# A change to a kernel

A Trainium2 kernel in raw Bass for eight cores. Each change is traced through the code before it is run; then its result is given, and at the end why.

## The inputs

From the reference program:

~~~python
D_MODEL = 2048
BATCH = 2
SEQ = 4096
DEPTH = 1
CHUNK = 64
D_LRU = 1024
LRU_HEADS = 16
LRU_HEAD_DIM = D_LRU // LRU_HEADS
LRU_CONV = 4
LRU_C = 8.0
D_SC = 1024
SC_CONV = 3
D_FF = 5632
FFN_CONV = 3
N_BRANCH = 2
EPS = 1e-6
IN_COLS = 2 * D_LRU + 3 * D_SC + N_BRANCH * D_MODEL
kernel_name = "hybrid_rglru_shortconv_convffn_block"
def setup_inputs(seed: int = 0) -> dict:
    key = jax.random.key(seed)
    ks = jax.random.split(key, 20)
    f32 = jnp.float32
    nrm = lambda k, shp, fan: jax.random.normal(k, shp, f32) * (fan ** -0.5)
    a0 = jax.random.uniform(ks[9], (D_LRU,), f32, 0.9, 0.999)
    return {
        "x": jax.random.normal(ks[0], (BATCH, SEQ, D_MODEL), f32),
        "g_mix": 1.0 + 0.02 * jax.random.normal(ks[1], (D_MODEL,), f32),
        "w_in": nrm(ks[2], (D_MODEL, IN_COLS), D_MODEL),
        "lru_conv_w": nrm(ks[3], (LRU_CONV, D_LRU), LRU_CONV),
        "lru_conv_b": 0.01 * jax.random.normal(ks[4], (D_LRU,), f32),
        "lru_wa": nrm(ks[5], (LRU_HEADS, LRU_HEAD_DIM, LRU_HEAD_DIM), LRU_HEAD_DIM),
        "lru_ba": 0.01 * jax.random.normal(ks[6], (D_LRU,), f32),
        "lru_wx": nrm(ks[7], (LRU_HEADS, LRU_HEAD_DIM, LRU_HEAD_DIM), LRU_HEAD_DIM),
        "lru_bx": 0.01 * jax.random.normal(ks[8], (D_LRU,), f32),
        "lru_lambda": jnp.log(a0) - jnp.log1p(-a0),
        "lru_w_out": nrm(ks[10], (D_LRU, D_MODEL), D_LRU),
        "sc_conv_w": nrm(ks[11], (SC_CONV, D_SC), SC_CONV),
        "sc_w_out": nrm(ks[12], (D_SC, D_MODEL), D_SC),
        "w_o": nrm(ks[13], (D_MODEL, D_MODEL), D_MODEL),
        "g_ffn": 1.0 + 0.02 * jax.random.normal(ks[14], (D_MODEL,), f32),
        "ffn_w_up": nrm(ks[15], (D_MODEL, 2 * D_FF), D_MODEL),
        "ffn_conv_w": nrm(ks[16], (FFN_CONV, 2 * D_FF), FFN_CONV),
        "ffn_w_down": nrm(ks[17], (D_FF, D_MODEL), D_FF),
        "g_final": 1.0 + 0.02 * jax.random.normal(ks[18], (D_MODEL,), f32),
    }
~~~

## The kernel

This version passes the check below. Parts that the changes do not touch are left out, as marked.

~~~python
import numpy as np
from contextlib import ExitStack
import concourse.bass as bass
import concourse.mybir as mybir
from concourse.bass_utils import run_bass_kernel_spmd
F32 = mybir.dt.float32
BF16 = mybir.dt.bfloat16
U8 = mybir.dt.uint8
AF = mybir.ActivationFunctionType
ALU = mybir.AluOpType
D = 2048
KC = 16
NWIN = 3
WM = 1028
W = 1026
HALO = 2
NG = 3
GW = 342
# ... lines 19 to 25 left out
SLAB = 8192
# ... lines 27 to 34 left out
NPAR = P_G1 + 16
NU = 32
NPRE = 24
SC = [("sc", c, p, t) for c in range(8) for p in "cvb" for t in range(3)]
NSTART = 5
# ... lines 40 to 46 stand in the diff
        plan[i][1].append(rest.pop(0))
        if i in (2, 4, 8, 10, 12, 13, 16, 18, 20, 21):
            plan[i][1].append(rest.pop(0))
    assert not rest
    for w in (1, 2):
        plan[8 * w - 2][1].append(("rs", w, 0))
        plan[8 * w - 2][2].append(("rs", w, 1))
    for c in range(8):
        plan[NPRE - 1 + c][2].append(("lg", c, 0))
        plan[NPRE + c][0].append(("lg", c, 1))
# ... lines 57 to 63 stand in the diff
        for p in PLAN[i][s]:
            if p[0] == "sc" and p[2:] == ("b", 0):
                if place == (s if s == 0 or ("sc", p[1], "v", 2) not in PLAN[i][1] else 2):
                    return p[1]
    return None
def piece_bank(p):
    return 6 + PIECE_NO[p] % 2
def evac_count(p):
    if p[0] == "sc":
        return p[2], 3 * p[1] + p[3] + 1
    return p[0], (2 if p[0] == "rs" else 3) * p[1] + p[2] + 1
# ... lines 75 to 88 left out
def result_order():
    order = [(("st0",), ()), (("bc0",), ())]
    def piece(p):
        last = ()
        if p[0] == "sc" and p[3] == 2 and sc_slab(p)[1] == 128:
            last = (sc_slab(p)[0],)
        if p[0] == "lg" and p[2] == 2:
            last = (("in", p[1]),)
        return (p, last)
# ... lines 98 to 105 stand in the diff
        order.append((("gx", i), ()))
        order += [piece(p) for p in PLAN[i][1]]
        if i + 2 < NU:
            order.append((("lx", i + 2), ()))
        order += [piece(p) for p in PLAN[i][2]]
    for j in range(16):
        for br in range(2):
            order.append((("ig", j, br), (("in", 20 + j),) if br == 1 else ()))
            order.append((("op", j, br), (("oc", j // 2),) if j % 2 == 1 and br == 1 else ()))
# ... lines 115 to 138 left out
RESULTS = result_order()
RESULT_NO = {key: n + 1 for n, (key, _) in enumerate(RESULTS)}
# ... lines 141 to 149 left out
def build_program():
    nc = bass.Bass("TRN2", target_bir_lowering=False)
    xw = nc.dram_tensor("xw", [NWIN * 1024, D], F32, kind="ExternalInput").ap()
    xpT_d = nc.dram_tensor("xpT", [NWIN, 128, KC, 1024], F32, kind="ExternalInput").ap()
# ... lines 154 to 160 left out
    gwa_d = nc.dram_tensor("gwa", [128, 8 * 128], F32, kind="ExternalInput").ap()
    gwx_d = nc.dram_tensor("gwx", [128, 8 * 128], F32, kind="ExternalInput").ap()
# ... lines 163 to 165 left out
    with ExitStack() as es:
# ... lines 167 to 169 left out
        def at(name, shape, dt, off):
            return nc.alloc_sbuf_tensor_at(name, shape, dt, offset=off)
        R_A = base0
        R_Z = R_A + 32896
        R_Y = R_Z + 16416
        R_C = R_Y + 16416
        R_D = R_C + 32832
        O_XT, O_RS, O_DG, O_SC = 34880, 43072, 47168, 49216
        D_SIZE = 57472
        R_E = R_D + D_SIZE
# ... lines 180 to 183 left out
        xT = at("xT", [128, 24, 1024], BF16, R_Y)
# ... lines 185 to 189 left out
        xcb = at("xcb", [128, 1024], BF16, R_D + 32832)
        xt = at("xt", [128, D], F32, R_D + O_XT)
        gg = [at("gg%d" % i, [128, W], F32, R_D + O_XT + 4128 * i) for i in range(2)]
        RS = at("RS", [128, 1024], F32, R_D + O_RS)
        wdg = at("wdg", [128, 4, 128], F32, R_D + O_DG)
        sb_c = at("sb_c", [128, WM], F32, R_D + O_SC)
        sb_cv = at("sb_cv", [128, WM], F32, R_D + O_SC + 4128)
        hs = [at("hs%d" % i, [128, W], F32, R_D + O_SC + 4128 * i) for i in range(2)]
        xm_off = [R_D + 4128 * k for k in range(8)] + [R_D + O_SC + 4128 * k for k in range(2)]
        xm_off += [R_Z + 4128 * k for k in range(3)] + [R_E + 3 * SLAB + 8256 + 4128 * k for k in range(3)]
        xm = [at("xm%d" % k, [128, WM], F32, xm_off[k]) for k in range(KC)]
# ... lines 201 to 207 stand in the diff
        h2T = at("h2T", [128, NG, KC, GW], BF16, R_C)
        o = R_D
        sgl = at("sgl", [128, W], F32, o + 16512)
        tm1 = at("tm1", [128, W], F32, o + 20640)
        xs = [at("xs%d" % i, [128, GW], F32, o + i * 1376) for i in range(8)]
        sq = [at("sq%d" % i, [128, GW], F32, o + (8 + i) * 1376) for i in range(2)]
        sacc = [at("sacc%d" % i, [128, 384], F32, o + O_RS + i * 1536) for i in range(2)]
        dg = at("dg", [128, 3, 128], F32, o + O_DG)
        wox = [at("wox%d" % i, [128, SLAB // 2], BF16, o + 24800 + i * SLAB) for i in range(2)]
# ... lines 217 to 225 left out
        gwa = at("gwa_s", [128, 8, 128], BF16, o); o += 2048
        gwx = at("gwx_s", [128, 8, 128], BF16, o); o += 2048
        sm = at("small", [128, 128], F32, o); o += 512
# ... lines 229 to 232 left out
        ps = nc.alloc_psum_tensor("ps", [128, 8, 512], F32)
        def sem(name):
            return es.enter_context(nc.semaphore(name))
        par_in, gw_in, identf_in = sem("par_in"), sem("gw_in"), sem("identf_in")
        slab_in = [sem("slab_in%d" % i) for i in range(NSLOT)]
# ... lines 238 to 244 stand in the diff
        stored = [sem("stored%d" % i) for i in range(TB)]
        result, xT_free = sem("result"), sem("xT_free")
# ... lines 247 to 252 stand in the diff
        gg_out = sem("gg_out")
        scc_out, sca_init = sem("scc_out"), sem("sca_init")
        sig_done = sem("sig_done")
        sq_done, rms_done = sem("sq_done"), sem("rms_done")
# ... lines 257 to 262 stand in the diff
        tap_done, xcb_done, ix_done, u_done, scan_done = sem("tap_done"), sem("xcb_done"), sem("ix_done"), sem("u_done"), sem("scan_done")
        hh_done, state_done, halo_done = sem("hh_done"), sem("state_done"), sem("halo_done")
        ylg_done = sem("ylg_done")
        cv_done, sct_done, z_done = sem("cv_done"), sem("sct_done"), sem("z_done")
        tm_done, pm_done, merged_done = sem("tm_done"), sem("pm_done"), sem("merged_done")
        wo_added, sacc_done, rs2_done, dg_done, h2_done = sem("wo_added"), sem("sacc_done"), sem("rs2_done"), sem("dg_done"), sem("h2_done")
        utap_done, gated_done, dn_added = sem("utap_done"), sem("gated_done"), sem("dn_added")
        fin_added, frs_done, fdg_done, fin_done = sem("fin_added"), sem("frs_done"), sem("fdg_done"), sem("fin_done")
        facc_done = sem("facc_done")
        evac = {"c": scc_out, "v": cv_done, "b": z_done, "rs": rs_out, "lg": gg_out}
        def colp(c0):
            return par[:, c0:c0 + 1]
        def ps3(b0):
            return ps[:, b0:b0 + 3, 0:GW]
        def v3(t_ap):
            return t_ap.rearrange("p (g n) -> p g n", g=NG)
        def v2(t_ap):
# ... lines 280 to 285 stand in the diff
            s = m // 2
            t = slab[SLOT[SLAB_NO[("wo", s)]]] if s < NSLOT else wox[s - NSLOT]
            return t[:, :].rearrange("p (k n) -> p k n", k=16), (m % 2) * 128
        def dn_pair(n):
            return 2 * ((3 + n) % 4)
        def tensor_program(pe):
# ... lines 292 to 301 left out
            def stats(a, b0, nb):
                for b in range(nb):
                    last = pe.matmul(ps[:, b0, b:b + 1], lhsT=a[:, b * 128:(b + 1) * 128], rhs=onesf[:, 0:1], start=True, stop=True)
                last.then_inc(result, 1)
            def spread(b0, nb):
                pe.matmul(ps[:, b0, 0:nb * 128], lhsT=onesf[:, :], rhs=dg[:, 0:nb, :], start=True, stop=True).then_inc(result, 1)
# ... lines 308 to 311 left out
            def piece(p):
                n, bk = PIECE_NO[p], piece_bank(p)
                if n >= 2:
                    name, cnt = evac_count(PIECES[n - 2])
                    pe.wait_ge(evac[name], cnt)
                if p[0] == "rs":
                    pe.wait_ge(wdg_done, 8 * p[1] + 4 * p[2] + 4)
                    pe.matmul(ps[:, bk, :], lhsT=onesf[:, :], rhs=wdg[:, :, :], start=True, stop=True).then_inc(result, 1)
                    return
                if p[0] == "sc":
                    key, w0 = sc_slab(p)
                    c0, c1 = sc_cols(p)
                else:
                    key, w0 = ("in", p[1]), 128
                    c0, c1 = 2 + GW * p[2], 2 + GW * (p[2] + 1)
                wait_slab(key)
                wv = slab_view(key, 16)
                for k in range(KC):
                    last = pe.matmul(ps[:, bk, 0:c1 - c0], lhsT=wv[:, k, w0:w0 + 128], rhs=hT[:, k, c0:c1],
                                     start=(k == 0), stop=(k == KC - 1))
                last.then_inc(result, 1)
            def lx_project(i):
                w, c = i // 8, i % 8
                b0 = lx_bank(i)
                if i == 0:
                    pe.wait_ge(scc_out, 2)
                elif i == 1:
                    pe.wait_ge(scc_out, 3)
                    pe.wait_ge(cv_done, 1)
                elif i < NPRE + 2:
                    pe.wait_ge(lx_scaled, i - 1)
                else:
                    pe.wait_ge(lx_copied, i - 1 - NPRE)
                if w == 0:
                    pe.wait_ge(w_scaled, 16 * (c // 2 + 1))
# ... lines 347 to 355 stand in the diff
                            r_ = xT[:, (16 * w + k) % 24, 512 * h:512 * (h + 1)]
                        else:
                            l_ = slab_view(("in", c), 16)[:, k, 0:128]
                            r_ = hT[:, k, 4 + 512 * h:4 + 512 * (h + 1)]
                        last = pe.matmul(ps[:, b0 + h, :], lhsT=l_, rhs=r_, start=(k == 0), stop=(k == KC - 1))
                    if w < NWIN and c == 7 and k in (3, 7, 11):
                        last.then_inc(xT_free, 1)
                last.then_inc(result, 1)
            def gate_matmul(i, which):
                for g in range(2):
                    last = pe.matmul(ps[:, 4 + g, :], lhsT=(gwa, gwx)[which][:, i % 8, :],
# ... lines 367 to 374 left out
            pe.matmul(ps[:, 6, :], lhsT=onesf[:, :], rhs=dg0[:, 4:8, :], start=True, stop=True)
            pe.wait_ge(mdg_done, 9)
            pe.matmul(ps[:, 7, 0:4], lhsT=onesf[:, :], rhs=dg0[:, 8, 0:4], start=True, stop=True).then_inc(result, 1)
            wait_slab(("in", 8))
            wv0 = slab_view(("in", 8), 16)
            for k in range(KC):
                pe.wait_ge(h_done, k + 1)
                for n in range(NSTART):
                    c0, c1 = sc_cols(SC[n])
                    w0 = sc_slab(SC[n])[1]
                    last = pe.matmul(ps[:, n, 0:c1 - c0], lhsT=wv0[:, k, w0:w0 + 128], rhs=hT[:, k, c0:c1],
# ... lines 386 to 396 stand in the diff
                if i >= 1:
                    pe.wait_ge(tanh_done, 2 * i)
                else:
                    pe.wait_ge(cv_done, 2)
                gate_matmul(i, 0)
                for p in PLAN[i][0]:
                    piece(p)
                pe.wait_ge(tanh_done, 2 * i + 1)
                gate_matmul(i, 1)
                for p in PLAN[i][1]:
                    piece(p)
# ... lines 408 to 539 left out
            for tb in range(TB):
                for m in range(KC):
# ... lines 542 to 544 left out
                    for cl in range(2 * FG):
                        gsrc = gated[(NGRP - 2 + cl // FG) % 2]
                        last = pe.matmul(ps[:, n % 6, 0:TBW], lhsT=wd[cl // 2][:, cl % 2, m * 128:(m + 1) * 128],
# ... lines 548 to 550 left out
                    if tb >= 1 and m == FSTAT_AT:
                        fin_stats(tb - 1)
                    if tb >= 1 and m == FCAST_AT:
                        fin_spread(tb - 1)
            fin_stats(TB - 1)
# ... lines 556 to 581 stand in the diff
                                   scale=colp(P_G1 + kk)).then_inc(w_scaled, 1)
            def sc_acc(c):
                act.wait_ge(cv_done, 3 * c + 3)
                act.activation(out=sb_c[:, 0:W], in_=sb_cv[:, 2:WM], func=AF.Copy,
                               scale=colp(P_SCW + c * 3 + 2)).then_inc(sca_init, 1)
            def read_piece(p, bk=None):
                bk = piece_bank(p) if bk is None else bk
                if p[0] == "sc" and p[2] == "c":
                    act.wait_ge(result, RESULT_NO[p])
                    if p[1] >= 1:
                        act.wait_ge(z_done, 3 * p[1])
                    c0, c1 = T3[p[3]], T3[p[3] + 1]
                    act.activation(out=sb_c[:, c0:c1], in_=ps[:, bk, 0:c1 - c0], func=AF.Copy).then_inc(scc_out, 1)
                elif p[0] == "lg":
                    act.wait_ge(result, RESULT_NO[p])
                    if p[1] >= 2:
                        act.wait_ge(ylg_done, p[1] - 1)
                    act.activation(out=gg[p[1] % 2][:, GW * p[2]:GW * (p[2] + 1)], in_=ps[:, bk, 0:GW],
                                   func=AF.Gelu_apprx_tanh).then_inc(gg_out, 1)
            def lx_copy(i):
                act.wait_ge(result, RESULT_NO[("lx", i)])
                act.wait_ge(scan_done, i - 1)
                act.activation(out=v2(ab[i % 2][:, 3:1027]), in_=ps[:, lx_bank(i):lx_bank(i) + 2, :], func=AF.Copy).then_inc(lx_copied, 1)
            def xc_start(i):
# ... lines 606 to 614 left out
                act.activation(out=xc[i % 2][:, :], in_=ab[i % 2][:, 3:1027], func=AF.Identity,
                               scale=colp(P_CW4 + c * 4 + 3), bias=colp(P_CB + c)).then_inc(xc_init, 1)
            def gate_tanh(i, which):
                act.wait_ge(result, RESULT_NO[(("ga", "gx")[which], i)])
# ... lines 619 to 623 left out
                dst = (rr, ii)[which][i % 2]
                pcol = (56, 64)[which] + i % 8
                act.activation(out=v2(dst[:, :]), in_=ps[:, 4:6, :], func=AF.Tanh,
                               bias=sm[:, pcol:pcol + 1], scale=0.5).then_inc(tanh_done, 1)
            act.wait_ge(par_in, 16)
            act.activation(out=sm[:, 48:56], in_=par[:, P_LAM:P_LAM + 8], func=AF.Exp, scale=-1.0).then_inc(lam_act, 1)
            act.wait_ge(lam_act, 1)
            act.activation(out=sm[:, 48:56], in_=sm[:, 48:56], func=AF.Ln, bias=1.0, scale=1.0).then_inc(lam_act, 1)
            for k in range(KC):
                act.wait_ge(xm_in[k], 16)
                if k >= 3:
                    act.wait_ge(macc_done, k - 2)
                dst = sacc0[:, 0:WM] if k == 0 else sq0[k % 2][:, :]
                act.activation(out=dst, in_=xm[k][:, :], func=AF.Square).then_inc(msq_done, 1)
            act.wait_ge(const_done, 9)
            act.activation(out=sm[:, 122:123], in_=sm[:, 72:73], func=AF.Sqrt)
# ... lines 640 to 661 stand in the diff
                q, c = i % 2, i % 8
                gate_tanh(i, 0)
                if i >= 1:
                    for p in PLAN[i - 1][2]:
                        read_piece(p)
# ... lines 667 to 671 left out
                for p in PLAN[i][0]:
# ... lines 673 to 679 left out
                act.activation(out=ab[q][:, 0:1024], in_=rr[q][:, :], func=AF.Exp, scale=sm[:, 8 + c:9 + c],
                               bias=sm[:, 8 + c:9 + c]).then_inc(a_done, 1)
                act.activation(out=rr[q][:, :], in_=rr[q][:, :], func=AF.Exp, scale=sm[:, c:c + 1],
                               bias=sm[:, c:c + 1]).then_inc(a2_done, 1)
                act.wait_ge(a2_done, i + 1)
                act.activation(out=rr[q][:, :], in_=rr[q][:, :], func=AF.Sqrt, scale=-1.0,
                               bias=1.0).then_inc(root_done, 1)
                if acc_place(i, 2) is not None:
                    sc_acc(acc_place(i, 2))
                for p in PLAN[i][1]:
                    read_piece(p)
                if i + 1 < NPRE:
                    act.activation(out=sm[:, 121:122], in_=sm[:, 72:73], func=AF.Tanh)
                if i < 14:
# ... lines 694 to 704 stand in the diff
                act.wait_ge(result, RESULT_NO[("ig", j, br)])
                if br == 1:
                    act.wait_ge(tm_done, j + 1)
                elif j >= 1:
                    act.wait_ge(merged_done, j)
                act.activation(out=v3(sgl[:, :]), in_=ps3(0), func=AF.Sigmoid).then_inc(sig_done, 1)
            def wo_rms(g):
                act.wait_ge(result, RESULT_NO[("st", g)])
                if g >= 1:
                    act.wait_ge(rs2_done, g)
                act.activation(out=sm[:, 80:83], in_=ps[:, 6, 0:3], func=AF.Sqrt, scale=1.0 / D,
                               bias=sm[:, 72:73]).then_inc(rms_done, 1)
            for g in range(NG):
                for m in range(KC):
                    n = KC * g + m
                    act.wait_ge(wo_added, n + 1)
                    if m == 0:
                        if g >= 2:
                            act.wait_ge(result, RESULT_NO[("st", g - 2)])
                        dst = sacc[g % 2][:, 0:GW]
                    else:
                        if n >= 3:
                            act.wait_ge(sacc_done, (KC - 1) * g + max(m - 2, 0))
                        dst = sq[n % 2][:, :]
                    act.activation(out=dst, in_=xr[:, m, g * GW:(g + 1) * GW], func=AF.Square).then_inc(sq_done, 1)
# ... lines 730 to 732 left out
            for G in range(NGRP):
                for cl in range(FG):
                    u = G * FG + cl
                    for wi in range(2):
                        act.wait_ge(result, RESULT_NO[("up", G, cl, wi)])
# ... lines 738 to 744 left out
                        act.activation(out=v3(upr[wi][:, :]), in_=ps3(3 * wi), func=AF.Copy).then_inc(raw_out, 1)
# ... lines 746 to 748 left out
                        act.activation(out=v3(acc[wi][:, :]), in_=ps3(3 * wi), func=AF.Copy,
                                       scale=colp(pc + 2)).then_inc(acc_out, 1)
# ... lines 751 to 754 left out
            def fin_rms(tb):
                act.wait_ge(result, RESULT_NO[("fst", tb)])
                if tb >= 1:
                    act.wait_ge(frs_done, tb)
                act.activation(out=sm[:, 80:82], in_=ps[:, 6, 0:2], func=AF.Sqrt, scale=1.0 / D,
                               bias=sm[:, 72:73]).then_inc(frms_done, 1)
            for tb in range(TB):
                for m in range(KC):
# ... lines 763 to 766 left out
                    if m == 0:
                        if tb >= 2:
                            act.wait_ge(result, RESULT_NO[("fst", tb - 2)])
                        dst = facc[tb % 2][:, :]
                    else:
                        if n >= 4:
                            act.wait_ge(facc_done, (KC - 1) * tb + max(m - 4, 0))
                        dst = fsq[n % 4][:, :]
                    act.activation(out=dst, in_=xr[:, m, HALO + tb * TBW:HALO + (tb + 1) * TBW],
                                   func=AF.Square).then_inc(fsq_done, 1)
# ... lines 777 to 779 left out
        def vector_program(dve):
            def window_diag(w, h):
                if h == 0:
                    dve.wait_ge(wrms_done, w + 1)
# ... lines 784 to 795 left out
            def sc_taps(c):
                dve.wait_ge(sca_init, c + 1)
                for s, tap in enumerate((1, 0)):
                    if s:
                        dve.wait_ge(sct_done, 2 * c + s)
                    dve.scalar_tensor_tensor(out=sb_c[:, 0:W], in0=sb_cv[:, tap:tap + W],
                                             scalar=colp(P_SCW + c * 3 + tap), in1=sb_c[:, 0:W], op0=ALU.mult,
                                             op1=ALU.add).then_inc(sct_done, 1)
                dve.wait_ge(sct_done, 2 * c + 2)
            def read_piece(p, bk=None):
                bk = piece_bank(p) if bk is None else bk
                if p[0] == "sc" and p[2] == "v":
                    c0, c1 = T3[p[3]], T3[p[3] + 1]
                    dve.wait_ge(result, RESULT_NO[p])
                    dve.wait_ge(scc_out, 3 * p[1] + p[3] + 1)
                    if p[1] >= 1:
                        dve.wait_ge(sca_init, p[1])
                    dve.tensor_tensor(out=sb_cv[:, c0:c1], in0=ps[:, bk, 0:c1 - c0], in1=sb_c[:, c0:c1],
                                      op=ALU.mult).then_inc(cv_done, 1)
                elif p[0] == "sc" and p[2] == "b":
                    if p[3] == 0:
                        sc_taps(p[1])
                    dve.wait_ge(result, RESULT_NO[p])
                    c0, c1 = GW * p[3], GW * (p[3] + 1)
                    dve.tensor_tensor(out=zT[:, p[1], c0:c1], in0=ps[:, bk, 0:GW], in1=sb_c[:, c0:c1],
                                      op=ALU.mult).then_inc(z_done, 1)
                elif p[0] == "rs":
                    dve.wait_ge(result, RESULT_NO[p])
                    dve.tensor_copy(out=RS[:, 512 * p[2]:512 * (p[2] + 1)], in_=ps[:, bk, :]).then_inc(rs_out, 1)
                    if p[2] == 0:
                        window_diag(p[1], 1)
            def lx_scale(i):
                w, c, q = i // 8, i % 8, i % 2
                dve.wait_ge(result, RESULT_NO[("lx", i)])
# ... lines 830 to 838 left out
            def conv(i):
# ... lines 840 to 846 left out
                for s, tap in enumerate((2, 1, 0)):
                    if s:
                        dve.wait_ge(tap_done, 3 * i + s)
                    dve.scalar_tensor_tensor(out=xc[q][:, :], in0=ab[q][:, tap:tap + 1024], scalar=colp(P_CW4 + c * 4 + tap),
                                             in1=xc[q][:, :], op0=ALU.mult, op1=ALU.add).then_inc(tap_done, 1)
                dve.wait_ge(tap_done, 3 * i + 3)
                if i >= 1:
                    dve.wait_ge(result, RESULT_NO[("gx", i - 1)])
                dve.tensor_copy(out=xcb[:, :], in_=xc[q][:, :]).then_inc(xcb_done, 1)
            dve.memset(sm[:, 72:73], EPS).then_inc(const_done, 1)
# ... lines 857 to 859 left out
            dve.memset(sm[:, 16:40], 0.0).then_inc(const_done, 1)
            dve.wait_ge(lam_act, 2)
            dve.tensor_scalar(out=sm[:, 0:8], in0=sm[:, 48:56], scalar1=-8.0, scalar2=None, op0=ALU.mult).then_inc(const_done, 1)
            dve.tensor_scalar(out=sm[:, 8:16], in0=sm[:, 48:56], scalar1=-4.0, scalar2=None, op0=ALU.mult).then_inc(const_done, 1)
            dve.wait_ge(par_in, 16)
            dve.tensor_scalar(out=sm[:, 56:64], in0=par[:, P_BA:P_BA + 8], scalar1=0.5, scalar2=None, op0=ALU.mult).then_inc(const_done, 1)
            dve.tensor_scalar(out=sm[:, 64:72], in0=par[:, P_BX:P_BX + 8], scalar1=0.5, scalar2=None, op0=ALU.mult).then_inc(const_done, 1)
            dve.wait_ge(const_done, 9)
            dve.wait_ge(msq_done, 1)
            for k in range(1, KC):
# ... lines 870 to 872 left out
                dve.tensor_tensor(out=sacc0[:, 0:WM], in0=sacc0[:, 0:WM], in1=sq0[k % 2][:, :], op=ALU.add).then_inc(macc_done, 1)
            dve.wait_ge(identf_in, 16)
            dve.wait_ge(mrms_done, 1)
            dve.reciprocal(out=sm[:, 112:121], in_=sm[:, 96:105]).then_inc(mrs_done, 1)
            dve.wait_ge(mrs_done, 1)
            for b in range(9):
                dve.tensor_scalar(out=dg0[:, b, :], in0=identf[:, :], scalar1=sm[:, 112 + b:113 + b], scalar2=None,
                                  op0=ALU.mult).then_inc(mdg_done, 1)
            dve.wait_ge(result, RESULT_NO[("bc0",)])
            for k in range(KC):
# ... lines 883 to 894 stand in the diff
            for p in PRE[2]:
                read_piece(p)
            for i in range(NU):
                q, k, c = i % 2, i // 8, i % 8
                if i >= 1:
                    for p in PLAN[i - 1][2]:
                        read_piece(p)
# ... lines 902 to 912 left out
                dve.scalar_tensor_tensor(out=ii[q][:, :], in0=ii[q][:, :], scalar=1.0, in1=xc[q][:, :],
                                         op0=ALU.add, op1=ALU.mult).then_inc(ix_done, 1)
# ... lines 915 to 922 left out
                dst = rr[q][:, :] if k < NWIN else hs[q][:, 2:W]
                dve.tensor_tensor_scan(out=dst, data0=ab[q][:, 0:1024], data1=ii[q][:, :],
                                       initial=sm[:, 16 + c:17 + c], op0=ALU.mult, op1=ALU.add).then_inc(scan_done, 1)
# ... lines 926 to 932 left out
                else:
                    dve.wait_ge(hh_done, c + 1)
                    dve.tensor_copy(out=hs[q][:, 0:2], in_=sm[:, 24 + 2 * c:26 + 2 * c]).then_inc(halo_done, 1)
# ... lines 936 to 941 left out
            for j in range(16):
                for br in range(2):
                    dve.wait_ge(result, RESULT_NO[("op", j, br)])
# ... lines 945 to 947 left out
                    else:
# ... lines 949 to 951 left out
                        dve.tensor_tensor(out=merged[:, :, j, :], in0=v3(sgl[:, :]), in1=v3(tm1[:, :]),
                                          op=ALU.add).then_inc(merged_done, 1)
            def wo_sum(g, m):
# ... lines 955 to 959 left out
                dve.tensor_tensor(out=a, in0=a, in1=sq[n % 2][:, :], op=ALU.add).then_inc(sacc_done, 1)
            def wo_diag(g):
                dve.wait_ge(rms_done, g + 1)
                if g >= 1:
                    dve.wait_ge(dg_done, 3 * g)
                    dve.wait_ge(result, RESULT_NO[("bc", g - 1)])
                dve.reciprocal(out=sm[:, 84:87], in_=sm[:, 80:83]).then_inc(rs2_done, 1)
# ... lines 967 to 970 left out
            def wo_norm(g, k):
                if k == 0:
                    dve.wait_ge(result, RESULT_NO[("bc", g)])
                dve.scalar_tensor_tensor(out=h2T[:, g, k, :], in0=xr[:, k, g * GW:(g + 1) * GW], scalar=colp(P_G2 + k),
                                         in1=ps[:, 7, 0:GW], op0=ALU.mult, op1=ALU.mult).then_inc(h2_done, 1)
# ... lines 976 to 993 left out
            def up_tap(u, s, wi):
# ... lines 995 to 1000 left out
                dve.scalar_tensor_tensor(out=acc[wi][:, HALO:W], in0=upr[wi][:, HALO - sh:W - sh],
                                         scalar=colp(pc + tap), in1=acc[wi][:, HALO:W], op0=ALU.mult,
                                         op1=ALU.add).then_inc(utap_done, 1)
            def up_gate(u):
# ... lines 1005 to 1007 left out
                if G >= 2 and cl == 0:
                    dve.wait_ge(result, RESULT_NO[("dn", G - 2, KC - 1)])
                if u == 0:
                    dve.wait_ge(result, RESULT_NO[("wo", NG - 1, KC - 1)])
                dve.tensor_tensor(out=gated[G % 2][:, cl, :], in0=sgf[:, HALO:W], in1=acc[1][:, HALO:W],
                                  op=ALU.mult).then_inc(gated_done, 1)
            for G in range(NGRP):
# ... lines 1015 to 1021 left out
                if down:
                    H, u = G - 1, G * FG + FG - 1
                    for m in range(KC):
                        d0 = dn_pair(m)
                        dve.wait_ge(result, RESULT_NO[("dn", H, m)])
                        if H >= 1:
                            dve.wait_ge(dn_added, 16 * (H - 1) + m + 1)
                        dst = xr[:, m, HALO:W].rearrange("p (b n) -> p b n", b=2)
                        dve.tensor_tensor(out=dst, in0=ps[:, d0:d0 + 2, :], in1=dst, op=ALU.add).then_inc(dn_added, 1)
# ... lines 1031 to 1036 left out
            def fin_diag(tb):
                dve.wait_ge(frms_done, tb + 1)
                if tb >= 1:
                    dve.wait_ge(fdg_done, 2 * tb)
                    dve.wait_ge(result, RESULT_NO[("fbc", tb - 1)])
                dve.reciprocal(out=sm[:, 84:86], in_=sm[:, 80:82]).then_inc(frs_done, 1)
# ... lines 1043 to 1046 left out
            def fin_norm(tb, k):
                if k == 0:
                    dve.wait_ge(result, RESULT_NO[("fbc", tb)])
# ... lines 1050 to 1054 left out
            for tb in range(TB):
                for m in range(KC):
                    n = KC * tb + m
                    dve.wait_ge(result, RESULT_NO[("fn", tb, m)])
                    x3 = xr[:, m, HALO + tb * TBW:HALO + (tb + 1) * TBW]
                    dve.tensor_tensor(out=x3, in0=ps[:, n % 6, 0:TBW], in1=x3, op=ALU.add).then_inc(fin_added, 1)
# ... lines 1061 to 1071 left out
        def gpsimd_program(pool):
            where = {"in": w_inp, "oc": w_oc, "wo": w_o, "up": w_up, "dn": w_dn}
            def load_slab(j):
# ... lines 1075 to 1078 left out
                elif sl >= 2:
                    pool.wait_ge(result, RESULT_NO[("lx", NPRE - 1)])
                pool.dma_start(out=slab[sl][:, :].rearrange("p (a n) -> p a n", a=2),
                               in_=where[key[0]][key[1], :, :].rearrange("p (a n) -> p a n", a=2)).then_inc(slab_in[sl], 16)
            def load_xT(m):
# ... lines 1084 to 1105 stand in the diff
                if SLABS[j] == ("up", 0):
                    pool.wait_ge(ylg_done, 8)
                    for i in range(2):
                        pool.dma_start(out=wox[i][:, :].rearrange("p (a n) -> p a n", a=2),
                                       in_=w_o[NSLOT + i, :, :].rearrange("p (a n) -> p a n", a=2)).then_inc(wox_in[i], 16)
                load_slab(j)
            for tb in range(TB):
                for m in range(1, KC):
# ... lines 1114 to 1118 left out
                    pool.tensor_tensor(out=a, in0=a, in1=fsq[n % 4][:, :], op=ALU.add).then_inc(facc_done, 1)
        def sync_program(sp):
            sp.dma_start(out=par[:, :], in_=par_d[:, :]).then_inc(par_in, 16)
            for k in range(KC):
                sp.dma_start(out=xm[k][:, :], in_=xmT_d[:, k, :]).then_inc(xm_in[k], 16)
            sp.dma_start(out=identf[:, :], in_=id_d[:, :]).then_inc(identf_in, 16)
            def load_weights(h):
                if h >= 2:
                    sp.wait_ge(w_scaled, 8 * (h - 1))
# ... lines 1128 to 1161 stand in the diff
                g, m = n // KC, n % KC
                if n >= 8:
                    sp.wait_ge(wo_added, n - 7)
                    sp.wait_ge(xs_in[n % 8], 16 * (n // 8))
                sp.dma_start(out=xs[n % 8][:, :], in_=xmT_d[:, m, 2 + g * GW:2 + (g + 1) * GW]).then_inc(xs_in[n % 8], 16)
            for tb in range(TB):
                for h in range(4):
                    sp.wait_ge(fin_done, KC * tb + 4 * h + 4)
                    sp.dma_start(out=out_d[:, 4 * h:4 * h + 4, tb * TBW:(tb + 1) * TBW],
                                 in_=xr[:, 4 * h:4 * h + 4, HALO + tb * TBW:HALO + (tb + 1) * TBW]).then_inc(stored[tb], 16)
            for tb in range(TB):
                sp.wait_ge(stored[tb], 64)
# ... lines 1174 to 1181 left out
def _perm_cols(w, order, width=128):
    return np.ascontiguousarray(np.concatenate([w[:, c * width:(c + 1) * width] for c in order], axis=1))
def kernel(x, g_mix, w_in, lru_conv_w, lru_conv_b, lru_wa, lru_ba, lru_wx, lru_bx, lru_lambda,
# ... lines 1185 to 1192 left out
    order = []
# ... lines 1194 to 1219 left out
    gwa, gwx = blkdiag(lru_wa), blkdiag(lru_wx)
# ... lines 1221 to 1260 left out
~~~

## The check

Each version is built for the chip and then run in the instruction-level simulator with its race detector on. The run must end, and the outputs must be finite and agree with the reference within bounds. A version can fail by a data race, a semaphore race, a deadlock, NaN or inf, wrong values, a read of memory that it has not written, or a refusal by the build. The simulator fills memory that was never written with NaN and refuses most reads of bytes that still belong to an earlier tile.

## Change 1, to the kernel above

~~~diff
--- before.py
+++ after.py
@@ -40,7 +40,6 @@
 def piece_plan():
     rest = list(SC[NSTART:])
     pre = [[rest.pop(0) for _ in range(7)], [rest.pop(0) for _ in range(3)], [rest.pop(0) for _ in range(3)]]
-    pre[1] += [("rs", 0, 0), ("rs", 0, 1)]
     plan = [[[], [], []] for _ in range(NU)]
     for i in range(22):
         plan[i][0].append(rest.pop(0))
@@ -57,7 +56,8 @@
         plan[NPRE + c][1].append(("lg", c, 2))
     return pre, plan
 PRE, PLAN = piece_plan()
-PIECES = [p for ps_ in PRE for p in ps_] + [p for u in PLAN for s in u for p in s]
+ROOTS0 = [("rs", 0, 0), ("rs", 0, 1)]
+PIECES = PRE[0] + PRE[1] + ROOTS0 + PRE[2] + [p for u in PLAN for s in u for p in s]
 PIECE_NO = {p: n for n, p in enumerate(PIECES)}
 def acc_place(i, place):
     for s in range(2):
@@ -98,8 +98,9 @@
     order += [piece(p) for p in SC[:NSTART]]
     for s in range(3):
         order += [piece(p) for p in PRE[s]]
-        if s < 2:
-            order.append((("lx", s), ()))
+        if s == 1:
+            order += [(("lx", 0), ()), (("ws",), ()), (("lx", 1), ())]
+            order += [piece(p) for p in ROOTS0]
     for i in range(NU):
         order.append((("ga", i), ()))
         order += [piece(p) for p in PLAN[i][0]]
@@ -201,7 +202,9 @@
         sq0 = [at("sqa%d" % i, [128, WM], F32, R_E + 3 * SLAB + 4128 * i) for i in range(2)]
         dg0 = at("dg0", [128, 9, 128], F32, R_E + 3 * SLAB)
         sacc0 = at("sacc_m", [128, 9 * 128], F32, R_D + O_RS)
-        xt0 = [at("xt0_%d" % i, [128, D], F32, R_D + 8192 * i) for i in range(4)]
+        xf = [at("xf%d" % i, [128, 1024], F32, R_D + (4096 * i if i < 8 else O_XT + 4096 * (i - 8))) for i in range(10)]
+        wsq = [at("wsq%d" % i, [128, 1024], F32, R_E + 3 * SLAB + 4096 * i) for i in range(2)]
+        wacc = at("wacc", [128, 1024], F32, R_D + O_RS)
         wst = [at("wst%d" % i, [128, 8, 256], F32, R_Y + 32768 + 8192 * i) for i in range(2)]
         wlx = at("wlx", [128, 4, KC, 256], BF16, R_E + 2 * SLAB)
         xr = at("xr", [128, KC, W], F32, R_A)
@@ -238,7 +241,7 @@
         xm_in = [sem("xm_in%d" % i) for i in range(KC)]
         xT_in = [sem("xT_in%d" % i) for i in range(6)]
         wst_in = [sem("wst_in%d" % i) for i in range(2)]
-        xt0_in = [sem("xt0_in%d" % i) for i in range(4)]
+        xf_in = [sem("xf_in%d" % i) for i in range(10)]
         xt_in = sem("xt_in")
         xs_in = [sem("xs_in%d" % i) for i in range(8)]
         wox_in = [sem("wox_in%d" % i) for i in range(2)]
@@ -247,6 +250,7 @@
         lam_act = sem("lam_act")
         msq_done, mrms_done = sem("msq_done"), sem("mrms_done")
         w_scaled = sem("w_scaled")
+        wsq_done, odd_cast = sem("wsq_done"), sem("odd_cast")
         ssq, ss2, wrms_done = sem("ssq"), sem("ss2"), sem("wrms_done")
         tanh_done, lx_copied, xc_init = sem("tanh_done"), sem("lx_copied"), sem("xc_init")
         a_done, a2_done, root_done = sem("a_done"), sem("a2_done"), sem("root_done")
@@ -257,6 +261,7 @@
         fsq_done, frms_done = sem("fsq_done"), sem("frms_done")
         raw_out, acc_out, silu_done = sem("raw_out"), sem("acc_out"), sem("silu_done")
         const_done = sem("const_done")
+        wacc_done, even_cast = sem("wacc_done"), sem("even_cast")
         macc_done, mrs_done, mdg_done, h_done = sem("macc_done"), sem("mrs_done"), sem("mdg_done"), sem("h_done")
         wrs_done, wdg_done, rs_out = sem("wrs_done"), sem("wdg_done"), sem("rs_out")
         lx_scaled, lh_in, lh_out = sem("lx_scaled"), sem("lh_in"), sem("lh_out")
@@ -280,6 +285,12 @@
             return t_ap.rearrange("p (g n) -> p g n", g=2)
         def slab_view(key, k):
             return slab[SLOT[SLAB_NO[key]]][:, :].rearrange("p (k n) -> p k n", k=k)
+        def xf_of(k):
+            if k < 2:
+                return 8 + k, 1
+            return (k - 2) % 8, (k - 2) // 8 + 1
+        def xT_use(m):
+            return 1 if m < 10 else 2
         def lx_bank(i):
             return 2 * (i % 2)
         def wo_view(m):
@@ -347,9 +358,14 @@
                 if w == NWIN:
                     wait_slab(("in", c))
                 for k in range(KC):
-                    if w < NWIN and c == 0 and k % 4 == 0:
+                    if i == 0:
+                        if k % 2 == 0:
+                            pe.wait_ge(even_cast, k // 2 + 1)
+                        else:
+                            pe.wait_ge(odd_cast, k // 2 + 1)
+                    elif 1 <= w < NWIN and c == 0 and k % 4 == 0:
                         m = 4 * w + k // 4
-                        pe.wait_ge(xT_in[m % 6], 16 * (m // 6 + 1))
+                        pe.wait_ge(xT_in[m % 6], 16 * xT_use(m))
                     for h in range(2):
                         if w < NWIN:
                             l_ = wlx[:, c // 2, k, (c % 2) * 128:(c % 2) * 128 + 128]
@@ -386,11 +402,15 @@
                                      start=(k == 0), stop=(k == KC - 1))
                     if k == KC - 1:
                         last.then_inc(result, 1)
-            for s in range(3):
-                for p in PRE[s]:
-                    piece(p)
-                if s < 2:
-                    lx_project(s)
+            for p in PRE[0] + PRE[1]:
+                piece(p)
+            lx_project(0)
+            pe.wait_ge(cv_done, 2)
+            pe.wait_ge(wacc_done, KC - 1)
+            stats(wacc, 4, 8)
+            lx_project(1)
+            for p in ROOTS0 + PRE[2]:
+                piece(p)
             pe.wait_ge(gw_in, 32)
             for i in range(NU):
                 pe.wait_ge(xcb_done, i + 1)
@@ -556,26 +576,42 @@
             fin_spread(TB - 1)
         def scalar_program(act):
             def tile_squares(n):
-                w, t = n // 8, n % 8
-                if w == 0:
-                    act.wait_ge(xt0_in[t % 4], 16 * (t // 4 + 1))
-                    tile = xt0[t % 4]
-                else:
-                    act.wait_ge(xt_in, 16 * (n - 7))
-                    tile = xt
-                act.activation(out=tile[:, :], in_=tile[:, :], func=AF.Square, accum_out=sm[:, 40 + t:41 + t]).then_inc(ssq, 1)
+                t = n % 8
+                act.wait_ge(xt_in, 16 * (n - 7))
+                if n == 8:
+                    act.wait_ge(odd_cast, 1)
+                    act.wait_ge(even_cast, 1)
+                    act.wait_ge(wsq_done, 2)
+                act.activation(out=xt[:, :], in_=xt[:, :], func=AF.Square, accum_out=sm[:, 40 + t:41 + t]).then_inc(ssq, 1)
+            def chunk_squares(k):
+                b, use = xf_of(k)
+                act.wait_ge(xf_in[b], 16 * use)
+                if k == 0:
+                    act.wait_ge(result, RESULT_NO[("st0",)])
+                elif k == 1:
+                    act.wait_ge(result, RESULT_NO[("bc0",)])
+                elif k >= 3:
+                    act.wait_ge(wacc_done, k - 2)
+                dst = wacc if k == 0 else wsq[k % 2]
+                act.activation(out=dst[:, :], in_=xf[b][:, :], func=AF.Square).then_inc(wsq_done, 1)
+                if k % 2 == 1:
+                    act.activation(out=xT[:, k, :], in_=xf[b][:, :], func=AF.Copy).then_inc(odd_cast, 1)
+            def first_rms():
+                act.wait_ge(result, RESULT_NO[("ws",)])
+                act.activation(out=sm[:, 88:96], in_=ps[:, 4, 0:8], func=AF.Sqrt, scale=1.0 / D,
+                               bias=sm[:, 72:73]).then_inc(wrms_done, 1)
             def window_rms(w):
-                act.wait_ge(ssq, 8 * w + 8)
-                if w >= 1:
-                    act.wait_ge(wdg_done, 8 * w)
+                act.wait_ge(ssq, 8 * w)
+                act.wait_ge(wdg_done, 8 * w)
                 act.activation(out=sm[:, 104:112], in_=sm[:, 40:48], func=AF.Copy).then_inc(ss2, 1)
-                act.wait_ge(ss2, w + 1)
+                act.wait_ge(ss2, w)
                 act.activation(out=sm[:, 88:96], in_=sm[:, 104:112], func=AF.Sqrt, scale=1.0 / D,
                                bias=sm[:, 72:73]).then_inc(wrms_done, 1)
             def scale_weights(h):
                 act.wait_ge(wst_in[h % 2], 16 * (h // 2 + 1))
                 if h == 2:
                     act.wait_ge(h_done, KC)
+                    act.wait_ge(wacc_done, KC - 1)
                 for k in range(8):
                     kk = 8 * (h % 2) + k
                     act.activation(out=wlx[:, h // 2, kk, :], in_=wst[h % 2][:, k, :], func=AF.Copy,
@@ -640,22 +676,28 @@
             act.wait_ge(result, RESULT_NO[("st0",)])
             act.activation(out=sm[:, 96:105], in_=ps[:, 4, 0:9], func=AF.Sqrt, scale=1.0 / D,
                            bias=sm[:, 72:73]).then_inc(mrms_done, 1)
+            chunk_squares(0)
+            chunk_squares(1)
             scale_weights(0)
             scale_weights(1)
+            for k in range(2, 6):
+                chunk_squares(k)
             for n in range(3):
                 read_piece(SC[n], n)
+            chunk_squares(6)
             sc_acc(0)
-            for t in range(4):
-                tile_squares(t)
-            for p in PRE[0][4:7]:
+            for k in range(7, 10):
+                chunk_squares(k)
+            for n, p in enumerate(PRE[0][4:7]):
                 read_piece(p)
-            for t in range(4, 8):
-                tile_squares(t)
-            window_rms(0)
+                chunk_squares(10 + n)
+            for k in range(13, KC):
+                chunk_squares(k)
             sc_acc(1)
+            first_rms()
             scale_weights(2)
+            scale_weights(3)
             xc_start(0)
-            scale_weights(3)
             tile_squares(8)
             tile_squares(9)
             for i in range(NU):
@@ -694,11 +736,8 @@
                     tile_squares(10 + i)
                 if i in (5, 13):
                     window_rms((i + 3) // 8)
-                if i == 0:
-                    scale_weights(4)
-                    scale_weights(5)
-                elif i <= 2:
-                    scale_weights(5 + i)
+                if i < 4:
+                    scale_weights(4 + i)
             act.wait_ge(ylg_done, 8)
             for n in range(32):
                 j, br = n // 2, n % 2
@@ -883,12 +922,36 @@
                 dve.scalar_tensor_tensor(out=hT[:, k, :], in0=xm[k][:, :], scalar=colp(P_G1 + k),
                                          in1=ps[:, 5:8, :].rearrange("p b n -> p (b n)")[:, 0:WM], op0=ALU.mult,
                                          op1=ALU.mult).then_inc(h_done, 1)
+            def chunk_sum(k):
+                if k >= 1:
+                    dve.wait_ge(wsq_done, k + 1)
+                    if k >= 2:
+                        dve.wait_ge(wacc_done, k - 1)
+                    dve.tensor_tensor(out=wacc[:, :], in0=wacc[:, :], in1=wsq[k % 2][:, :], op=ALU.add).then_inc(wacc_done, 1)
+                if k % 2 == 0:
+                    b, use = xf_of(k)
+                    dve.wait_ge(xf_in[b], 16 * use)
+                    dve.tensor_copy(out=xT[:, k, :], in_=xf[b][:, :]).then_inc(even_cast, 1)
+            for k in range(3):
+                chunk_sum(k)
             for n in range(3, NSTART):
                 read_piece(SC[n], n)
-            for p in PRE[0] + PRE[1][0:3]:
+            chunk_sum(3)
+            read_piece(PRE[0][0])
+            chunk_sum(4)
+            chunk_sum(5)
+            for n in range(3):
+                read_piece(PRE[0][1 + n])
+                chunk_sum(6 + n)
+            for k in range(9, 11):
+                chunk_sum(k)
+            for n, p in enumerate(PRE[1]):
+                chunk_sum(11 + n)
                 read_piece(p)
+            for k in range(14, KC):
+                chunk_sum(k)
             window_diag(0, 0)
-            for p in PRE[1][3:5]:
+            for p in ROOTS0:
                 read_piece(p)
             lx_scale(0)
             conv(0)
@@ -1084,22 +1147,22 @@
                 w, p = m // 4, m % 4
                 if m in (4, 5):
                     pool.wait_ge(w_scaled, 64)
-                elif m >= 6:
+                else:
                     pw, pp = (m - 6) // 4, (m - 6) % 4
                     if pp < 3:
                         pool.wait_ge(xT_free, 3 * pw + pp + 1)
                     else:
                         pool.wait_ge(result, RESULT_NO[("lx", 8 * pw + 7)])
-                    pool.wait_ge(xT_in[m % 6], 16 * (m // 6))
+                    if xT_use(m) == 2:
+                        pool.wait_ge(xT_in[m % 6], 16)
                 pool.dma_start(out=xT[:, 4 * (m % 6):4 * (m % 6) + 4, :],
                                in_=xpT_d[w, :, 4 * p:4 * p + 4, :]).then_inc(xT_in[m % 6], 16)
-            pool.dma_start(out=gwa[:, :, :].rearrange("p k n -> p (k n)"), in_=gwa_d[:, :]).then_inc(gw_in, 16)
-            pool.dma_start(out=gwx[:, :, :].rearrange("p k n -> p (k n)"), in_=gwx_d[:, :]).then_inc(gw_in, 16)
+            pool.wait_ge(xm_in[11], 16)
             load_slab(0)
             pool.wait_ge(xm_in[KC - 1], 16)
             load_slab(1)
-            for m in range(4):
-                load_xT(m)
+            pool.dma_start(out=gwa[:, :, :].rearrange("p k n -> p (k n)"), in_=gwa_d[:, :]).then_inc(gw_in, 16)
+            pool.dma_start(out=gwx[:, :, :].rearrange("p k n -> p (k n)"), in_=gwx_d[:, :]).then_inc(gw_in, 16)
             for j in range(2, len(SLABS)):
                 for m in XT_BEFORE.get(j, ()):
                     load_xT(m)
@@ -1128,34 +1191,42 @@
                     sp.wait_ge(wst_in[h % 2], 16 * (h // 2))
                 sp.dma_start(out=wst[h % 2][:, :, :].rearrange("p k n -> p (k n)"),
                              in_=w_lx[h // 2, :, 2048 * (h % 2):2048 * (h % 2) + 2048]).then_inc(wst_in[h % 2], 16)
+            def load_chunk(k):
+                b, use = xf_of(k)
+                if use == 2:
+                    sp.wait_ge(wsq_done, k - 7)
+                    if k % 2 == 0:
+                        sp.wait_ge(even_cast, (k - 8) // 2 + 1)
+                    else:
+                        sp.wait_ge(odd_cast, (k - 8) // 2 + 1)
+                    sp.wait_ge(xf_in[b], 16)
+                elif k >= 2:
+                    sp.wait_ge(h_done, b + 1)
+                sp.dma_start(out=xf[b][:, :], in_=xpT_d[0, :, k, :]).then_inc(xf_in[b], 16)
             def load_tile(n):
-                if n < 8:
-                    if n < 4:
-                        sp.wait_ge(h_done, 8)
-                    else:
-                        sp.wait_ge(ssq, n - 3)
-                        sp.wait_ge(xt0_in[n % 4], 16)
-                    sp.dma_start(out=xt0[n % 4][:, :], in_=xw[128 * n:128 * (n + 1), :]).then_inc(xt0_in[n % 4], 16)
+                if n == 8:
+                    sp.wait_ge(wsq_done, 2)
+                    sp.wait_ge(even_cast, 1)
+                    sp.wait_ge(odd_cast, 1)
                 else:
-                    if n > 8:
-                        sp.wait_ge(ssq, n)
-                        sp.wait_ge(xt_in, 16 * (n - 8))
-                    sp.dma_start(out=xt[:, :], in_=xw[128 * n:128 * (n + 1), :]).then_inc(xt_in, 16)
+                    sp.wait_ge(ssq, n - 8)
+                    sp.wait_ge(xt_in, 16 * (n - 8))
+                sp.dma_start(out=xt[:, :], in_=xw[128 * n:128 * (n + 1), :]).then_inc(xt_in, 16)
+            load_chunk(0)
+            load_chunk(1)
             load_weights(0)
             load_weights(1)
-            for n in range(8):
-                load_tile(n)
+            for k in range(2, 10):
+                load_chunk(k)
             load_weights(2)
             load_weights(3)
+            for k in range(10, KC):
+                load_chunk(k)
             load_tile(8)
-            load_weights(4)
-            load_tile(9)
-            load_weights(5)
-            load_tile(10)
-            load_weights(6)
-            load_tile(11)
-            load_weights(7)
-            for n in range(12, 24):
+            for h in range(4, 8):
+                load_weights(h)
+                load_tile(5 + h)
+            for n in range(13, 24):
                 load_tile(n)
             sp.wait_ge(ylg_done, 8)
             for n in range(NG * KC):
~~~

### Trace

1. Hunks in order.
- Plan: the two `rs` pieces leave `PRE[1]` and become `ROOTS0`. `PIECES` puts them between `PRE[1]` and `PRE[2]`.
- `result_order`: after `PRE[1]` come lx0, the new `("ws",)`, lx1, then `ROOTS0`.
- Buffers: `xt0` goes; `xf` (10 x 4096 B), `wsq` (2) and `wacc` arrive.
- Semaphores: `xf_in`, `wsq_done`, `odd_cast`, `wacc_done`, `even_cast`.
- Helpers: `xf_of`, `xT_use`.
- PE: lx0 waits on the casts; stats of `wacc` go into bank 4; the prologue is reordered.
- ACT: `chunk_squares`, `first_rms`, a new prologue order, and `scale_weights(4..7)` in units 0 to 3.
- DVE: `chunk_sum`, interleaved with the piece reads.
- Pool: xT loads 0 to 3 go; gate weights load after slabs 0 and 1.
- SP: `load_chunk`, with the tiles from 8 on.

2. Piece numbers. `PRE[0]` holds pieces 0 to 6, `PRE[1]` 7 to 9, the roots 10 and 11, and `PRE[2]` 12 to 14. The old numbering was the same, so banks 6 and 7 alternate as before. PE issues PRE0, PRE1, lx0, stats, lx1, roots, PRE2, which matches `RESULT_NO`.

3. Is the memory under `xf` free? `xf[b]` for b < 8 spans 4096b to 4096b+4096 of R_D and overlaps `xm[b-1]` and `xm[b]`. `sp.wait_ge(h_done, b + 1)` covers both. `xf[8]` and `xf[9]` fill 34880 to 43072, above `xcb` (ends at 34880) and up to O_RS; no `xm` lies there.

4. Are `wacc` and `wsq` free? `wacc` overlays `sacc0`; chunk 0 waits for `("st0",)`, by which point PE has read it. `wsq` overlays `sq0` and `dg0` (4608 B, so into `wsq[1]`); chunk 1 waits for `("bc0",)`, and chunk 2 follows it on ACT. `wsq` ends at 8192, below `xm[13]` at 8256. `scale_weights(2)` writes `wlx[:, 1]` over `wsq`, and its added `act.wait_ge(wacc_done, KC - 1)` closes that.

5. Bank 4. SC[4] is read by DVE before `pe.wait_ge(cv_done, 2)`, and stats come after that wait. Could gate 0 overwrite bank 4 before `first_rms` reads it? PE waits for `xcb_done` 1, which DVE raises in `conv(0)`, after `window_diag(0, 0)` with its `dve.wait_ge(wrms_done, w + 1)`. That orders it.

6. The `wacc_done` counts. `chunk_sum(k)` increments only for k >= 1, so count k means chunk k has been added. `chunk_squares(k)` writes `wsq[k % 2]`, last read by `chunk_sum(k - 2)`, and waits for `wacc_done` k-2. The protection is right; it also ties ACT to DVE at a distance of two chunks.

7. The ACT and DVE orders side by side. ACT: chunks 0 and 1, `scale_weights(0)` and `(1)`, then `for k in range(2, 6): chunk_squares(k)`, and only then `for n in range(3): read_piece(SC[n], n)`. DVE: `for k in range(3): chunk_sum(k)`, then `for n in range(NSTART)` from 3, that is SC[3] and SC[4], then `chunk_sum(3)`.

Running it:
- ACT chunk 0: `wsq_done` 1. Chunk 1: `wsq_done` 2, `odd_cast` 1.
- DVE `chunk_sum(0)`: `even_cast` 1. `chunk_sum(1)` waits for `wsq_done` 2, then `wacc_done` 1.
- ACT chunk 2: no `wacc_done` wait; `wsq_done` 3. DVE `chunk_sum(2)`: `wacc_done` 2.
- ACT chunk 3 waits for `wacc_done` 1 and passes. Chunk 4 waits for 2 and passes; `wsq_done` 5.
- ACT chunk 5 waits for `wacc_done` 3. Only `chunk_sum(3)` brings the count to 3.

8. Can DVE reach `chunk_sum(3)` without ACT? SC lists, for c = 0, pieces c0, c1, c2, v0, v1, v2, so SC[3] is `("sc", 0, "v", 0)`. Its reader does `dve.wait_ge(scc_out, 3 * p[1] + p[3] + 1)`, which is `scc_out` >= 1. The printed increment of `scc_out` is ACT's own `.then_inc(scc_out, 1)` in the `"c"` branch of `read_piece`, and its first call, SC[0], stands after chunk 5 in the ACT stream. The Trainium skill's page on PSUM calls the ScalarE and VectorE queues strict FIFO, so ACT cannot take SC[0] ahead of chunk 5, nor DVE take `chunk_sum(3)` ahead of SC[3].

The cycle is: ACT chunk 5 -> DVE `chunk_sum(3)` -> DVE read of SC[3] -> ACT read of SC[0] -> ACT chunk 5.

9. Might some other engine feed these counts? `wacc_done` is raised in the printed code only by `chunk_sum`, and this prologue of both engines stands whole in the diff. With `scc_out` at 0, PE also stops at lx0 with `pe.wait_ge(scc_out, 2)`. SP still lacks enough casts to finish its chunks. No other engine breaks the cycle.

10. The remaining places, briefly. `xT_in` has one use per semaphore for m = 4 to 9 and a second for m = 10 and 11, as `xT_use` says. `ssq` is n-7 after tile n, and `load_tile(n)` waits for n-8, which is consistent. `load_weights(6)` waits for `w_scaled` 40, raised in unit 0 before ACT needs tile 11. `XT_BEFORE` is left out. The new operands are legal: ACT and DVE read F32 in SBUF and write BF16 in SBUF, and PE reads F32 `wacc`.

11. Could a race show before the stop? Up to chunk 5, `wacc` is ordered by `wsq_done` 2 and by `dve.wait_ge(wacc_done, k - 1)`, `wsq` by step 6, and each `xf` by its own `xf_in` and the waits in `load_chunk`. Each odd or even chunk has one caster, and the `xT` rows are distinct. None is visible there.

12. Weighing: the cycle of step 8 rests on program order and counts alone, so every schedule meets it in the prologue. Nothing found earlier competes with it. The forecast is that ACT and DVE block each other at chunk 5 and the run never ends.

Verdict before the run: it deadlocks (chance of passing: 2 in 100).

### Result

The version deadlocked.

~~~text
DeadlockException: Deadlock detected!
simulate(): machine quiescent with 5 timeline(s) still parked — deadlock:
  Core 0: DVE waits for ACT, ACT waits for DVE.
  Core 0: DVE is stuck at I-14995 (EventSemaphore, just before kernel.py:852): scc_out (Sem176) is 0 and must be >= 1. ACT I-12931 (Activation, kernel.py:630) would add 1, but comes 4 instructions after I-12927, where ACT is stuck; 23 more instructions would add to it.
  Core 0: ACT is stuck at I-12927 (EventSemaphore, just before kernel.py:596): wacc_done (Sem187) is 2 and must be >= 3. DVE I-15002 (TensorTensor, kernel.py:930) would add 1, but comes 7 instructions after I-14995, where DVE is stuck; 12 more instructions would add to it.
  Core 0: PE is stuck at I-298 (EventSemaphore, just before kernel.py:341): cv_done (Sem208) is 0 and must be >= 3. DVE I-14996 (TensorTensor, kernel.py:852) would add 1, but comes 1 instruction after I-14995, where DVE is stuck; 23 more instructions would add to it.
  Core 0: PL is stuck at I-18073 (EventSemaphore, just before kernel.py:1144): result (Sem158) is 9 and must be >= 14. PE I-315 (Matmult, kernel.py:341) would add 1, but comes 17 instructions after I-298, where PE is stuck; 613 more instructions would add to it.
  Core 0: SP is stuck at I-18660 (EventSemaphore, just before kernel.py:1205): even_cast (Sem188) is 2 and must be >= 3. DVE I-15010 (TensorCopy, kernel.py:934) would add 1, but comes 15 instructions after I-14995, where DVE is stuck; 5 more instructions would add to it.
~~~

## Trying a fix

Step 8 found this fault: ACT waits at chunk 5 for `wacc_done` 3 (now 2), DVE at SC[3] for `scc_out` 1 (now 0). PE, PL and SP follow. ACT must read SC[0] to SC[2] before chunk 5; moving that chunk keeps every wait.

~~~diff
--- before.py
+++ after.py
@@ -681,8 +681,9 @@
             scale_weights(0)
             scale_weights(1)
-            for k in range(2, 6):
+            for k in range(2, 5):
                 chunk_squares(k)
             for n in range(3):
                 read_piece(SC[n], n)
+            chunk_squares(5)
             chunk_squares(6)
             sc_acc(0)
~~~

Chunk 4 needs only `wacc_done` 2, which DVE raises before SC[3]. The three reads then free SC[3], SC[4], `chunk_sum(3)`, SC[5] and `chunk_sum(4)`, so chunks 5 and 6 pass, and `sc_acc(0)` follows `cv_done` 3. The later prologue waits close when recounted. The main risk is the left-out `XT_BEFORE`: `w_scaled` 64 now comes in unit 3, and Pool might hold a slab behind it. Passing is likelier than not. Chance of passing: 77 in 100.

The patched version passed the check.

The run confirms that the order closes in the simulator; it was not run on a chip. The patch cures the fault and gives up only chunk 5's place ahead of the three c reads. "ACT must read SC[0] to SC[2] before chunk 5" is too strong: `chunk_sum(3)` stands behind SC[3] and SC[4], which need `scc_out` 1 and 2, so SC[2] could wait. `chunk_sum(3)` ahead of DVE's reads is another place.

## Why change 1 failed

The deciding rule comes from the code's program order and counts, with the Trainium skill's page on PSUM, which calls the ScalarE and VectorE queues strict FIFO. Before the change, ACT went from `scale_weights(1)` straight to the three c reads, with no chunk work between them that waited for DVE. A chip would hang too by that rule (not run).

The trace in hindsight. The forecast was right. Steps 7 and 8 decided it.

Step 3 is false in "overlaps `xm[b-1]` and `xm[b]`" for b = 0: `xf[0]` covers 0 to 4096 and meets `xm[0]` alone; `h_done` 1 still covers it.

Step 9's claim that PE stops at lx0 is wrong: the message has PE parked earlier, at a piece of `PRE[0]`.

Step 9's finding that no other engine breaks the cycle holds: the message parks all five. Step 10 left `XT_BEFORE` open; the patched version passed with it as it stands.

To carry over. When work that passes counts both ways, here through a two-deep buffer, is interleaved into in-order engines, write their streams side by side and check that each wait's raising instruction does not stand, directly or through another engine, behind a wait on the first engine's later work.
